# A change to a kernel

A Trainium2 kernel in raw Bass. Each change is traced through the code before it is run; then its result is given, and at the end why.

## The inputs

From the reference program:

~~~python
D_MODEL = 1024
BATCH = 1
SEQ = 256
DEPTH = 2
MEM_LEN = 256
HEAD_DIM = 64
ROPE_THETA = 500000.0
ROPE_DIM = HEAD_DIM // 4
NORM_EPS = 1e-5
POOL_WINDOWS = (2, 4, 8, 16)
POOL_GROUPS = 4
POOL_GROUP_DIM = D_MODEL // 16
POOL_DIM = POOL_GROUPS * POOL_GROUP_DIM
MOBA_HEADS = (D_MODEL - POOL_DIM) // HEAD_DIM
MOBA_DIM = MOBA_HEADS * HEAD_DIM
MOBA_BLOCK = 256
MOBA_TOPK = 3
MOBA_QC = 16
AB_IN = POOL_DIM + 3 * MOBA_DIM
NSA_HEADS = D_MODEL // HEAD_DIM
NSA_GROUPS = 4
NSA_HPG = NSA_HEADS // NSA_GROUPS
NSA_KV_DIM = NSA_GROUPS * HEAD_DIM
CMP_LEN = 32
CMP_STRIDE = 16
CMP_HIDDEN = 4 * HEAD_DIM
SLC_BLOCK = 64
SLC_TOPN = 16
WINDOW = 512
NSA_QC = 32
FORCE_SCORE = 1e4
C_IN = NSA_HEADS * HEAD_DIM + 6 * NSA_KV_DIM + 3 * NSA_HEADS
XA_HEADS = 4
XA_DIM = XA_HEADS * HEAD_DIM
D_FF = 2816
N_EXPERTS = 8
TOP_K = 2
D_FF_EXPERT = 3584
N_EVEN = (DEPTH + 1) // 2
N_ODD = DEPTH // 2
kernel_name = 'hybrid_pool_moba_nsa_moe_decoder'
~~~

The reference program's inputs, by name, type and shape:

~~~text
x: float32 [1, 256, 1024]
mem: float32 [1, 256, 1024]
positions: int32 [256]
norm_g: float32 [2, 3, 1024]
mem_g: float32 [1024]
final_g: float32 [1024]
w_in_ab: float32 [1, 1024, 2560]
pool_w: float32 [1, 4, 64, 64]
pool_scale: float32 [1, 256]
w_out_ab: float32 [1, 1024, 1024]
ffn_w_gate: float32 [1, 1024, 2816]
ffn_w_up: float32 [1, 1024, 2816]
ffn_w_down: float32 [1, 2816, 1024]
w_in_c: float32 [1, 1024, 2608]
cmp_pe_k: float32 [1, 32, 64]
cmp_pe_v: float32 [1, 32, 64]
cmp_k_w1: float32 [1, 2048, 256]
cmp_k_w2: float32 [1, 256, 64]
cmp_v_w1: float32 [1, 2048, 256]
cmp_v_w2: float32 [1, 256, 64]
w_out_c: float32 [1, 1024, 1024]
router_w: float32 [1, 1024, 8]
moe_w_gate: float32 [1, 8, 1024, 3584]
moe_w_up: float32 [1, 8, 1024, 3584]
moe_w_down: float32 [1, 8, 3584, 1024]
xa_wq: float32 [2, 1024, 256]
xa_wkv: float32 [2, 1024, 512]
xa_wo: float32 [2, 256, 1024]
~~~

## The kernel

This version passes the check below. Parts that the changes do not touch are left out, as marked.

~~~python
import math
from contextlib import ExitStack, contextmanager
import numpy as np
import concourse.bass as bass
from concourse import mybir
F32 = mybir.dt.float32
F32R = mybir.dt.float32r
BF16 = mybir.dt.bfloat16
I32 = mybir.dt.int32
U32 = mybir.dt.uint32
ALU = mybir.AluOpType
ACT = mybir.ActivationFunctionType
AX = mybir.AxisListType.X
P = 128
D = 1024
S = 256
TT = S // P
# ... lines 18 to 41 left out
RING = 7
SLOT = 4096
PARTS = 4
# ... lines 45 to 66 left out
    def value(self, sem):
        n = self.n.get(sem.name, 0)
        per = self.per.get(sem.name, 0)
        return n if self.i is None or not per else self.i * per + n
    def next(self, sem, k=1):
        self.n[sem.name] = self.n.get(sem.name, 0) + k
        return self.value(sem)
    @contextmanager
    def loop(self, eng, start, count, per):
        before = dict(self.n)
# ... lines 77 to 92 left out
def build(nc, x, mem, positions, norm_g, mem_g, final_g, w_in_ab, pool_w, pool_scale, w_out_ab,
# ... lines 94 to 97 left out
    with ctx:
        def sb(name, shape, dt=F32):
            return ctx.enter_context(nc.sbuf_tensor(name, shape, dt))
        def sem(name):
            return ctx.enter_context(nc.semaphore(name))
# ... lines 103 to 120 left out
        before = sb("before", [P, P], BF16)
# ... lines 122 to 143 left out
        eps = sb("eps", [P, 1])
        ss = sb("ss", [P, 2, TT])
        rms = sb("rms", [P, TT])
        rstd = sb("rstd", [P, TT])
        first_table = sb("first_table", [P, 1])
# ... lines 149 to 159 left out
        gap = sb("gap", [P, 4, TT])
# ... lines 161 to 169 left out
        def early(name, shape, dt=F32):
            return trunk.enter_context(nc.sbuf_tensor(name, shape, dt))
        turned_x = ExitStack()
        hT = turned_x.enter_context(nc.sbuf_tensor("hT", [P, KD, S], F32))
        turned_x.close()
        hT_hi = early("hT_hi", [P, KD, S], F32R)
        kvm = early("kvm", [P, 2, TT, KV_COLS])
# ... lines 177 to 191 left out
        u = early("u", [P, TT, U_COLS])
# ... lines 193 to 232 left out
        w_hi = sb("w_hi", [P, STAGES, PART], F32R)
# ... lines 234 to 254 left out
        first_weights = [sem(f"first_weights_{q}") for q in range(PARTS)]
        weights_used = sem("weights_used")
        act_turn_full, act_turn_done = sem("act_turn_full"), sem("act_turn_done")
        dve_turn_full, dve_turn_done = sem("dve_turn_full"), sem("dve_turn_done")
# ... lines 259 to 286 left out
        hi_ready, lo_ready = sem("hi_ready"), sem("lo_ready")
        part_used = sem("part_used")
        e_silu_ready, e_act_ready, e_turned = sem("e_silu_ready"), sem("e_act_ready"), sem("e_turned")
        a_hi_ready, a_lo_ready = sem("a_hi_ready"), sem("a_lo_ready")
        x_hi_ready, x_lo_ready = sem("x_hi_ready"), sem("x_lo_ready")
        silu_ready, act_ready = sem("silu_ready"), sem("act_ready")
        turned, aT_hi_ready, aT_lo_ready = sem("turned"), sem("aT_hi_ready"), sem("aT_lo_ready")
# ... lines 294 to 300 stand in the diff
        totals_full, totals_taken = sem("totals_full"), sem("totals_taken")
        selT_full, selT_ready = sem("selT_full"), sem("selT_ready")
# ... lines 303 to 310 left out
        last_added = sem("last_added")
        last_full = [sem(f"last_full_{c}") for c in range(2)]
# ... lines 313 to 319 stand in the diff
        def rows(w, r0, k):
            return w[bass.ds(r0, k * P), :].rearrange("(k p) n -> p k n", p=P)
# ... lines 322 to 338 left out
        MOE_FIRST = MID_FIRST + len(MID_UNITS)
        FIRST_BANKS = (2, 3, 0, 1)
        LAST = ESTEPS - 1
        FIRST_ORDER = [("g", 0), ("u", 0)]
# ... lines 343 to 346 left out
        FIRST_SLOTS = {ks: (MOE_FIRST + j) % RING for j, ks in enumerate(FIRST_ORDER)}
        LOOP_SLOTS = {ks: (MOE_FIRST + len(FIRST_ORDER) + j) % RING for j, ks in enumerate(LOOP_ORDER)}
        END_SLOT = (MOE_FIRST + len(FIRST_ORDER)) % RING
        FIRST_PARTS = PARTS * len(FIRST_ORDER)
        NPARTS = PARTS * len(LOOP_ORDER)
        SLOT_LOADS = {w: 16 * len(LOOP_ORDER) // RING for w in weights_ready}
        head_loads, mid_loads, trunk_loads = {}, {}, {}
        x_turned = {}
        def span(n):
            return min(KD, PART // n) * n
        def widths(n):
            flat = KD * n
            return [min(span(n), flat - at) for at in range(0, flat, span(n))]
# ... lines 360 to 416 left out
        def _(sp):
            t = Tally()
            def load(slot, dsts_srcs, depth):
                slot %= RING
                n = t.value(weights_used)
                if t.i is not None or n - depth + 2 > 0:
                    if t.i is not None or n >= depth:
                        sp.wait_ge(weights_used, n - depth + 2)
                t.next(weights_used)
                for dst, src in dsts_srcs(slot):
                    sp.dma_start(dst, src).then_inc(weights_ready[slot], 16)
# ... lines 428 to 435 left out
            def first_load():
                kind, w, at, n = HEAD_UNITS[0]
                for q in range(PARTS):
                    if q < 2:
                        half = slice(q * 512, (q + 1) * 512)
                        sp.dma_start(xs[:, :, half], x[0][:, half].rearrange("(t p) d -> p t d", p=P)).then_inc(x_loaded[q], 16)
                    sp.dma_start(slot_cols(0, n)[:, 2 * q:2 * q + 2, :],
# ... lines 443 to 451 left out
            for j, unit in enumerate(HEAD_UNITS):
                if j:
                    load(j, plain(unit), RING)
                if j == 2:
                    sp.dma_start(mem_x, mem[0].rearrange("(t p) d -> p t d", p=P)).then_inc(mem_loaded, 16)
                    with nc.allow_non_contiguous_dma(reason="small"):
                        sp.dma_start(pos_i[:, :], positions.rearrange("(t p) -> p t", p=P)).then_inc(small_loaded, 16)
                        for j in range(2):
                            sp.dma_start(pw[j * DH:(j + 1) * DH, :, :],
                                          pool_w[0].rearrange("(r j) c d -> j c r d", j=2)[j]).then_inc(small_loaded, 16)
                        sp.dma_start(rw[:, :, :], router_w[0].rearrange("(k p) e -> p k e", p=P)).then_inc(small_loaded, 16)
                        for v, w_ in enumerate((cmp_k_w2, cmp_v_w2)):
                            sp.dma_start(w2[:, v, :, :], w_[0].rearrange("(k p) d -> p k d", p=P)).then_inc(late_loaded, 16)
# ... lines 465 to 467 left out
            with t.loop(sp, 0, (FSTEPS - 1) // 2, {**per, weights_used: 4}) as i:
# ... lines 469 to 476 left out
            def ring_free(unit):
                if unit < RING:
                    sp.wait_ge(weights_used, t.value(weights_used) + unit - RING + 2)
                else:
                    sp.wait_ge(lo_ready, t.value(lo_ready) - PARTS * (RING - 1))
                t.next(lo_ready, PARTS)
            def expert(slot, kind, step, e):
# ... lines 484 to 491 left out
                sp.dma_start(dst, src).then_inc(weights_ready[slot], 16)
            for j, (kind, step) in enumerate(FIRST_ORDER):
                ring_free(j)
                expert(FIRST_SLOTS[kind, step], kind, step, 0)
            sp.wait_ge(routed, 1)
            n_loop = sp.value_load(rounds[0:1, 0:1], min_val=NE - 2, max_val=2 * NE - 2)
            with t.loop(sp, 0, n_loop, {lo_ready: NPARTS}) as it:
# ... lines 499 to 504 left out
            ring_free(RING)
            expert(END_SLOT, "d", LAST, NE - 1)
# ... lines 507 to 512 stand in the diff
            steps = [0]
            def step(ins):
                ins.then_inc(pool_step, 1)
                steps[0] += 1
                pool.wait_ge(pool_step, steps[0])
            step(pool.memset(zeros[:, :], 0.0))
            step(pool.memset(eps[:, :], EPS))
# ... lines 520 to 576 left out
            pool.wait_ge(routed, 1)
# ... lines 578 to 593 left out
                                            bass.IndirectOffsetOnAxis(ap=pair_row[:, j, tt:tt + 1], axis=0)).then_inc(pair_landed[j], 16)
            pool.wait_ge(pair_added, 2 * TT)
# ... lines 596 to 601 stand in the diff
            def clear():
                for full, done in ((act_turn_full, act_turn_done), (dve_turn_full, dve_turn_done), (pv_full, pv_done)):
# ... lines 604 to 699 left out
            def by_columns(hi_of, lo_of, bank_of, full, start, needs=None, insert=None, early=None):
# ... lines 701 to 703 left out
                for c in range(2):
                    b = [bank_of(tt, c) for tt in range(TT)]
                    for tt in range(TT):
# ... lines 707 to 710 left out
                        for k in range(2):
                            if c == tt == 0 and k == 1 and early is not None:
                                early()
# ... lines 714 to 725 left out
            def bank_free(full, done):
                if t.value(full):
                    pe.wait_ge(done, t.value(full))
                if full is dve_turn_full and y_turn.stand < t.value(xT_full):
                    turned_stand()
                    y_turn.stand = t.value(xT_full)
            def y_turn(blocks, bank=5):
                pe.wait_ge(heads_ready, t.next(heads_ready))
                if bank == 5:
                    bank_free(dve_turn_full, dve_turn_done)
# ... lines 736 to 751 left out
            def dve_turn(blocks, width=P, rows_=P):
                turn(blocks, dve_turn_full, dve_turn_done, 5, width, rows_)
# ... lines 754 to 778 left out
            def turn_probs(a, buf, is_causal, between=None, only=None, last=False):
                for tt, kc in blocks_of(is_causal)[slice(0, None) if only is None else only]:
# ... lines 781 to 792 left out
                    if by_dve(is_causal, tt, kc):
                        of_tile[dve_turn_done] = t.value(dve_turn_full)
# ... lines 795 to 817 left out
            def keep_going(bank, n):
                for _ in range(n):
                    pe.matmul(ps[:, bank, :], zeros[:, 0:DH].bitcast(BF16), zeros[:, :].bitcast(BF16), start=True, stop=True,
                              skip_group_check=True)
# ... lines 822 to 825 left out
            def second_k():
                pe.wait_ge(pv_done, t.value(pv_full))
                turn(keys_of(1), dve_turn_full, dve_turn_done, 7)
            def cross(layer, fresh):
# ... lines 830 to 835 left out
                keep_going(6, 10)
                x_turned[layer] = t.value(act_turn_full) + 1
                turn_probs(a, x_probs, False, lambda: keep_going(6, 3))
                y = t.value(xT_full)
                def turn_y(tt):
                    if layer == tt == 0:
                        keep_going(3, 3)
                    pe.wait_ge(heads_ready, t.next(heads_ready))
                    pe.wait_ge(act_turn_done, t.value(act_turn_full))
                    pe.wait_ge(dve_turn_done, t.value(dve_turn_full))
# ... lines 846 to 867 left out
            pe.wait_ge(consts_ready, 1)
            keep_going(6, 8)
# ... lines 870 to 875 stand in the diff
                project(512)
            pe.wait_ge(mem_loaded, 16)
# ... lines 878 to 984 left out
            gate_up(0, range(PARTS), fresh, lambda: turn_half(xs, 1, x_stands))
# ... lines 986 to 991 left out
            with t.loop(pe, 0, (FSTEPS - 3) // 2, {f_lo_ready: 12, f_part_used: 12, act_ready: 4, turned: 2}) as i:
                for s in range(2):
                    down(s)
                    gate_up(s + 2, range(PARTS))
            down(FSTEPS - 3)
            gate_up(FSTEPS - 1, range(PARTS))
# ... lines 998 to 1045 left out
            def compressed():
                pe.wait_ge(hid_ready, 1)
                bank_free(dve_turn_full, dve_turn_done)
# ... lines 1049 to 1056 left out
                mm.then_inc(dve_turn_full, 1)
                t.next(dve_turn_full)
            def cmp_scores():
                pe.wait_ge(cmp_kv_ready, 1)
                bank_free(dve_turn_full, dve_turn_done)
# ... lines 1062 to 1065 left out
                mm.then_inc(dve_turn_full, 1)
                t.next(dve_turn_full)
# ... lines 1068 to 1103 left out
            def nsa_turn_k(p):
                dve_turn(pairs_of((KS0 + p * P, KW0 + p * P)))
                k_stand[p] = t.value(dve_turn_full)
# ... lines 1107 to 1200 left out
            pe.wait_ge(rT_ready[0], 1)
            logits(0)
# ... lines 1203 to 1212 stand in the diff
            keep_going(7, 8)
            pe.wait_ge(members_ready, t.next(members_ready))
            b = 7
            pe.matmul(ps[:, b, 0:NE], before[:, :], member[:, 0, :], start=True, stop=True)
            pe.matmul(ps[:, b, NE:2 * NE], ones[:, :], member[:, 0, :], start=True, stop=False)
            pe.matmul(ps[:, b, NE:2 * NE], before[:, :], member[:, 1, :], start=False, stop=True).then_inc(dve_turn_full, 1)
            t.next(dve_turn_full)
            pe.matmul(ps[:, 6, 0:NE], ones[:, :], member[:, 0, :], start=True, stop=False)
            pe.matmul(ps[:, 6, 0:NE], ones[:, :], member[:, 1, :], start=False, stop=True).then_inc(totals_full, 1)
            keep_going(4, 4)
# ... lines 1223 to 1245 left out
            def part(terms, bnks, first_, last):
                pe.wait_ge(hi_ready, t.next(lo_ready))
                st = part.k % STAGES
                part.k += 1
                for (hi, lo, at), bnk in zip(terms, bnks):
                    w_h = w_hi[:, st, at:at + 512]
                    pe.matmul(ps[:, bnk, :], hi, w_h, start=first_ and (bnk != part.open), stop=False, skip_group_check=True)
# ... lines 1253 to 1257 left out
                mm.then_inc(part_used, 1)
                t.next(part_used)
            part.k = 0
            def e_wide(bnk, fresh=False, behind_first=None):
                for q in range(PARTS):
# ... lines 1263 to 1267 left out
                    part([(x_hi[:, 2 * q + n, :], x_lo[:, 2 * q + n, :], n * 512) for n in range(2)], (bnk, bnk),
                         q == 0, q == PARTS - 1)
            def e_down(first_, last):
                for q in range(PARTS):
                    part.open = None
                    part([(a_hi[:, q, :], a_lo[:, q, :], c * 512) for c in range(2)], (0, 1), first_ and q == 0,
                         last and q == PARTS - 1)
# ... lines 1275 to 1283 left out
            def expert(first_=False, last_=False):
                if not first_:
                    pe.wait_ge(x_hi_ready, t.value(gathered))
                    pe.wait_ge(x_lo_ready, t.value(gathered))
                for s in range(ESTEPS):
                    e_wide(4, first_ and s == 0, first_turn if first_ and s == 1 else None)
# ... lines 1290 to 1292 left out
                    if s or not first_:
                        pe.wait_ge(a_hi_ready, t.value(e_turned))
                        pe.wait_ge(a_lo_ready, t.value(e_turned))
                        if s == 1 and not first_:
                            pe.wait_ge(result_ready, t.next(result_ready))
                        e_down(s == 1, s == 0)
                    if s or not first_:
# ... lines 1300 to 1304 left out
            expert(first_=True)
            pe.wait_ge(routed, 1)
            n_loop = pe.value_load(rounds[0:1, 0:1], min_val=NE - 2, max_val=2 * NE - 2)
            with t.loop(pe, 0, n_loop, {lo_ready: NPARTS, part_used: NPARTS, e_act_ready: ESTEPS, e_turned: ESTEPS,
# ... lines 1309 to 1311 left out
            st = [(part.k + q) % STAGES for q in range(PARTS)]
            hi_at, lo_at = t.value(lo_ready), t.value(lo_ready)
            def last_down(c, first_terms):
                at = slice(c * 512, (c + 1) * 512)
                if first_terms:
                    pe.wait_ge(a_hi_ready, t.value(e_turned))
                    for q in range(PARTS):
                        pe.wait_ge(hi_ready, hi_at + q + 1)
                        pe.matmul(ps[:, c, :], a_hi[:, q, :], w_hi[:, st[q], at], start=False, stop=False, skip_group_check=True)
                    pe.wait_ge(a_lo_ready, t.value(e_turned))
                    for q in range(PARTS):
                        pe.matmul(ps[:, c, :], a_lo[:, q, :], w_hi[:, st[q], at], start=False, stop=False, skip_group_check=True)
                    return
                for q in range(PARTS):
                    pe.wait_ge(lo_ready, lo_at + q + 1)
                    mm = pe.matmul(ps[:, c, :], a_hi[:, q, :], w_lo[:, st[q], at], start=False, stop=(q == PARTS - 1),
# ... lines 1328 to 1346 left out
        def _(sc_):
            t = Tally()
            def step(ins):
                ins.then_inc(act_step, 1)
                sc_.wait_ge(act_step, t.next(act_step))
            def turned_block(dst, n=512, rows_=P, scale=1.0, bank=4):
                sc_.wait_ge(act_turn_full, t.next(act_turn_full))
                sc_.activation(dst, from_bank(bank, dst, n, rows_), ACT.Copy, scale=scale).then_inc(act_turn_done, 1)
# ... lines 1355 to 1357 left out
            def high(slot, q, width=PART, at=None):
# ... lines 1359 to 1362 left out
                sc_.activation(f_w_hi[:, high.k % F_STAGES, 0:width], ring[:, slot % RING, at:at + width],
                               ACT.Copy).then_inc(f_hi_ready, 1)
# ... lines 1365 to 1367 left out
            def pair_in(gain, k0, b):
                sc_.wait_ge(xT_full, t.next(xT_full))
                for n in range(2):
                    ins = sc_.activation(hT_hi[:, k0 + n, :], ps[:, b, n * S:(n + 1) * S], ACT.Copy, scale=gT[:, gain, k0 + n:k0 + n + 1])
# ... lines 1372 to 1397 left out
            def exps(a, buf, is_causal, between=None, scale=None, two_first=None, tts=range(TT)):
                for tt in tts:
# ... lines 1400 to 1407 left out
                    for c in range(4):
                        if tt == 0 and c == 2 and two_first is not None:
                            sc_.wait_ge(nmax_ready, 2 * a + 1)
                        ins = sc_.activation(pr[:, c, :], ps[:, 2 * tt + c // 2, c % 2 * keys:(c % 2 + 1) * keys], ACT.Exp,
                                             bias=nmax[:, a % 2, 4 * tt + c:4 * tt + c + 1],
                                             scale=1.0 if scale is None else scale[:, tt:tt + 1])
# ... lines 1414 to 1420 left out
            def y_high(ks, bank=5):
                sc_.wait_ge(xT_full, t.next(xT_full))
                sc_.activation(hT_hi[:, ks, :], ps[:, bank, :].rearrange("p (k s) -> p k s", k=2), ACT.Copy).then_inc(hT_hi_ready, 1)
            def k_stands(layer):
                sc_.wait_ge(act_turn_full, t.next(act_turn_full))
                sc_.activation(x_kT[layer], ps[:, 4, :].rearrange("p (j s) -> p j s", j=2), ACT.Copy, scale=SCALE).then_inc(act_turn_done, 1)
            def cross(layer, slot, then=None):
# ... lines 1428 to 1440 left out
                sc_.activation(x_qT[:, 0, :], ps[:, (c - 1) % 2, 0:S], ACT.Copy).then_inc(acc_free[0], 1)
# ... lines 1442 to 1448 left out
                for tt in range(TT):
                    sc_.wait_ge(xT_full, t.next(xT_full))
                    sc_.activation(hT_hi[:, 6:8, tt * P:(tt + 1) * P], ps[:, 4 + tt, 0:2 * P].rearrange("p (k s) -> p k s", k=2),
                                   ACT.Copy).then_inc(hT_hi_ready, 1)
# ... lines 1453 to 1494 left out
            sc_.activation(cos[:, :, :], red[:, 1], ACT.Sin, scale=-1.0, bias=half_pi[:, 0:1]).then_inc(tables_ready, 1)
# ... lines 1496 to 1529 left out
            sc_.activation(hT_hi[:, 0:2, :], u[:, 0:2, 0:S], ACT.Copy).then_inc(yT_hi_ready, 1)
# ... lines 1531 to 1559 left out
            def silus(s):
                for tt in range(TT):
                    sc_.activation(sgate[:, tt * FSTEP:(tt + 1) * FSTEP], ps[:, bank_of(s) + tt, 0:FSTEP], ACT.Silu,
                                   scale=rstd[:, tt:tt + 1]).then_inc(silu_ready, 1)
            def save_turned(s):
                sc_.wait_ge(turned, t.next(turned))
                sc_.activation(aT_hi[:, s % 2, :], ps[:, bank_of(s), :], ACT.Copy).then_inc(aT_hi_ready, 1)
            def next_up(s):
                high(up_slot(s), 0)
                save_turned(s - 1)
                for q in range(1, PARTS):
# ... lines 1571 to 1616 left out
            turned_block(qcT[2], scale=SCALE)
            turned_block(qcT[0], scale=SCALE)
            sc_.activation(first_table[:, :], half_pi[:, :], ACT.Exp)
            def gates():
                sc_.wait_ge(acc_free[0], 18)
                sc_.wait_ge(acc_free[1], 18)
                sc_.activation(sg[:, :, :], u[:, :, GL0:GL0 + 48], ACT.Tanh, scale=0.5).then_inc(gates_ready, 1)
# ... lines 1624 to 1626 left out
            def mlp_tanh():
                sc_.wait_ge(cube_ready, 1)
                sc_.activation(hid_rows, hid_cube, ACT.Tanh, scale=GELU_IN).then_inc(tanh_ready, 1)
            def cmp_exps():
                sc_.wait_ge(cmp_shifted, 1)
                sc_.activation(ec[:, :, :, :], sc[:, :, :, :], ACT.Exp).then_inc(cmp_exp, 1)
            def nsa_q(m):
                turned_block(nsa_qT[:, m, :, :].rearrange("p j s -> p (j s)"), scale=SCALE)
# ... lines 1635 to 1649 left out
            take(c_pieces(5, 0), rstd[:, 0:1])
# ... lines 1651 to 1702 left out
            for half in range(2):
                sc_.wait_ge(xT_full, t.value(xT_full) + 1)
                t.next(xT_full, 2)
                for n in range(2):
                    k = 4 * half + n
                    ins = sc_.activation(hT[:, k, :], ps[:, 4, n * S:(n + 1) * S], ACT.Copy, scale=gT[:, 5, k:k + 1])
# ... lines 1709 to 1716 stand in the diff
                        sc_.wait_ge(weights_ready[slot], t.next(weights_ready[slot], 16))
                    n = t.value(hi_ready)
                    if not isinstance(n, int) or n >= STAGES:
                        sc_.wait_ge(part_used, n - STAGES + 1)
                    sc_.activation(w_hi[:, high_e.k % STAGES, :], raw(slot, q), ACT.Copy).then_inc(hi_ready, 1)
                    t.next(hi_ready)
                    high_e.k += 1
            high_e.k = 0
            def scale_tokens(tt):
                sc_.wait_ge(tokens_gained, tt + 1)
                sc_.activation(h[:, tt, :], h[:, tt, :], ACT.Copy, scale=rstd[:, tt:tt + 1]).then_inc(tokens_ready, 1)
            def save_x():
                sc_.wait_ge(gathered, t.next(gathered))
                sc_.activation(x_hi[:, :, :].rearrange("p (b a) c -> p b (a c)", b=2), ps[:, 2:4, :], ACT.Copy).then_inc(x_hi_ready, 1)
            def save_down():
                sc_.activation(result[:, :].rearrange("p (c n) -> p c n", c=2), ps[:, 0:2, :], ACT.Copy).then_inc(result_ready, 1)
            def e_save_turned():
                sc_.wait_ge(e_turned, t.next(e_turned))
                sc_.activation(a_hi[:, :, :].rearrange("p a b -> p (a b)"), ps[:, 6, :], ACT.Copy).then_inc(a_hi_ready, 1)
            def expert(slots, first_=False, last_=False):
                for s in range(ESTEPS):
                    high_e(slots["g", s], range(2 if first_ and s == 0 else 0, PARTS))
                    if s or not first_:
                        e_save_turned()
                    if first_ and s in (1, 2):
                        scale_tokens(s - 1)
                    if s == 1 and not first_:
                        sc_.wait_ge(part_used, t.value(hi_ready) - PARTS)
                        save_down()
                    if s == 5 and last_:
                        sc_.wait_ge(selT_full, t.next(selT_full))
                        sc_.activation(selT[:, :], ps[:, 7, 0:S], ACT.Copy).then_inc(selT_ready, 1)
                    high_e(slots["u", s])
                    sc_.wait_ge(part_used, t.value(hi_ready) - PARTS)
                    sc_.activation(e_gate[:, :], ps[:, 4, :], ACT.Silu).then_inc(e_silu_ready, 1)
                    if s or not first_:
                        high_e(slots["d", s - 1 if s else LAST])
# ... lines 1754 to 1765 stand in the diff
            with t.loop(sc_, 0, n_loop, {**SLOT_LOADS, hi_ready: NPARTS, e_turned: ESTEPS, gathered: 1}) as it:
                expert(LOOP_SLOTS)
            expert(LOOP_SLOTS, last_=True)
            high_e(END_SLOT, range(3))
            e_save_turned()
            high_e(END_SLOT, (3,))
            sc_.activation(first_table[:, :], eps[:, :], ACT.Sqrt)
            for c in range(2):
                sc_.wait_ge(last_full[c], 1)
                sc_.activation(out_hi[:, c * 512:(c + 1) * 512], ps[:, c, :], ACT.Copy).then_inc(last_hi_ready, 1)
            for c in range(2):
                for tt in range(TT):
                    sc_.wait_ge(last_added, 2 * c + tt + 1)
                    half = slice(c * 512, (c + 1) * 512)
                    sc_.activation(result[:, half], xs[:, tt, half], ACT.Square, scale=D ** -0.5,
                                   accum_out=ss[:, c, tt:tt + 1]).then_inc(squared, 1)
                    sc_.wait_ge(squared, t.next(squared))
                    if c == 0:
# ... lines 1784 to 1795 stand in the diff
            def step(ins):
                ins.then_inc(dve_step, 1)
                ve.wait_ge(dve_step, t.next(dve_step))
            def turned_block(dst, n=512, scale=None):
                ve.wait_ge(dve_turn_full, t.next(dve_turn_full))
                if scale is None:
                    ins = ve.tensor_copy(dst, from_bank(5, dst, n))
                else:
                    ins = ve.tensor_scalar(dst, from_bank(5, dst, n), scale, None, ALU.mult)
# ... lines 1805 to 1825 left out
            def root(into=rstd):
                ve.wait_ge(rms_ready, t.next(rms_ready))
                ve.reciprocal(into[:, :], rms[:, :]).then_inc(rstd_ready, 1)
# ... lines 1829 to 1839 left out
            def add_x(tt, c, full, n):
                part = xs[:, tt, c * 512:(c + 1) * 512]
                ve.tensor_tensor(part, ps[:, acc(tt, full, n), :], part, ALU.add).then_inc(acc_free[tt], 1)
# ... lines 1843 to 1849 left out
            def project_in(slots, sizes, pieces, before_last=None):
                for j, (slot, n) in enumerate(zip(slots, sizes)):
                    if j == len(slots) - 2 and before_last is not None:
                        before_last()
                    for q, width in enumerate(widths(n)):
# ... lines 1855 to 1857 left out
                        if j and q == min(1, len(widths(n)) - 1):
                            take(pieces(j - 1, 1), rstd[:, 1:2], low.ended)
# ... lines 1860 to 1882 left out
            def turn_probs(to, is_causal, layer=None):
                for k, (tt, kc) in enumerate(blocks_of(is_causal)):
                    if by_dve(is_causal, tt, kc):
                        turned_block(to(slot_of(is_causal, k)))
                    elif not is_causal and tt == 0:
                        ve.wait_ge(act_turn_full, x_turned[layer])
# ... lines 1889 to 1894 left out
            def weighted(dst_of, gate_of=None, fresh=False, each=None, tts=range(TT), part=0):
                for tt in tts:
# ... lines 1897 to 1899 left out
                    step(ve.reciprocal(by, got[:, :, DH]))
# ... lines 1901 to 1913 left out
                    else:
                        ve.tensor_tensor(branch[part][:, tt], got, by, ALU.mult).then_inc(pv_done, 1)
                        ve.wait_ge(pv_done, t.value(pv_full))
                        step(ve.tensor_tensor(dst_of(tt), dst_of(tt), branch[part][:, tt], ALU.add))
            def rotate(rt, lo, hi, out_lo, out_hi, n):
# ... lines 1919 to 1926 left out
                step(ve.tensor_tensor(out_hi, r[2], r[3], ALU.add))
            def in_pairs(cols):
                return cols.rearrange("p (j b d) -> p b j d", j=2, b=2)
            def cross(layer, slot, then=None):
# ... lines 1931 to 1937 left out
                if layer == 0:
                    ve.wait_ge(dve_turn_full, t.next(dve_turn_full))
# ... lines 1940 to 1944 left out
                tops(3 + 9 * layer, False, rstd)
# ... lines 1946 to 1971 left out
            ve.reciprocal(counts[:, :], counts[:, :]).then_inc(counts_ready, 1)
# ... lines 1973 to 2118 left out
            def add_down(c, tt, full, n):
                ve.wait_ge(full, n)
                part = xs[:, tt, c * 512:(c + 1) * 512]
                ve.tensor_tensor(part, ps[:, 2 * tt + c, :], part, ALU.add).then_inc(ffn_added, 1)
# ... lines 2123 to 2161 left out
            def mlp_cube():
                ve.wait_ge(mlp_squared, 1)
                step(ve.tensor_scalar(hid_cube, hid_cube, GELU_CUBE, 1.0, ALU.mult, ALU.add))
                ve.tensor_tensor(hid_cube, ps[:, 7, 0:CMP_HID], hid_cube, ALU.mult).then_inc(cube_ready, 1)
            def mlp_gelu():
                ve.wait_ge(tanh_ready, 1)
                step(ve.tensor_scalar(hid_rows, hid_rows, 0.5, 0.5, ALU.mult, ALU.add))
                ve.tensor_tensor(hid_rows, ps[:, 7, 0:CMP_HID], hid_rows, ALU.mult).then_inc(gelu_ready, 1)
            def turned_hidden():
                ve.wait_ge(dve_turn_full, t.next(dve_turn_full))
# ... lines 2172 to 2181 left out
            def compressed():
                ve.wait_ge(dve_turn_full, t.next(dve_turn_full))
# ... lines 2184 to 2193 left out
            def cmp_copy():
                ve.wait_ge(dve_turn_full, t.next(dve_turn_full))
                ve.tensor_copy(cmp_sT[:, :, :].rearrange("p g s -> p (g s)"), ps[:, 5, :]).then_inc(dve_turn_done, 1)
                ve.wait_ge(dve_turn_done, t.value(dve_turn_full))
                ve.nop().then_inc(cmp_copied, 1)
            def cmp_add():
                ve.wait_ge(dve_turn_full, t.next(dve_turn_full))
                for tt in range(TT):
                    for p in range(2):
                        at = (2 * tt + p) * P
                        ins = ve.tensor_tensor(sc[:, tt, 8 * p:8 * (p + 1), :].rearrange("p (b h) n -> p b h n", b=2),
                                               ps[:, 5, at:at + P].rearrange("p (h r) -> p h r", h=4)[:, :, 0:2 * NCMP]
                                               .rearrange("p h (b n) -> p b h n", b=2),
                                               cmask[:, tt].unsqueeze(1).to_broadcast([P, 2, 4, NCMP]), ALU.add)
                ins.then_inc(dve_turn_done, 1)
                ve.wait_ge(dve_turn_done, t.value(dve_turn_full))
# ... lines 2210 to 2215 left out
            def cmp_weigh():
                flat = ec[:, :, :, :].rearrange("p t h n -> p (t h) n")
                ve.wait_ge(cmp_exp, 1)
                step(ve.tensor_reduce(cmx[:, 1, :], flat, AX, ALU.add))
                step(ve.tensor_scalar(cmx[:, 1, :], cmx[:, 1, :], 1e-30, None, ALU.max))
                step(ve.reciprocal(cmx[:, 2, :], cmx[:, 1, :]))
# ... lines 2222 to 2237 left out
            def cmp_result(p, tt):
# ... lines 2239 to 2242 left out
                else:
                    ins = ve.tensor_tensor(at, at, ps[:, 6 + tt, :], ALU.add)
# ... lines 2245 to 2247 left out
            take(c_pieces(5, 1), rstd[:, 1:2], in_parts)
# ... lines 2249 to 2322 left out
            for half in range(2):
                ve.wait_ge(xT_full, t.next(xT_full, 2))
                for n in range(2):
                    k = 4 * half + 2 + n
                    ins = ve.tensor_scalar(hT[:, k, :], ps[:, 5, n * S:(n + 1) * S], gT[:, 5, k:k + 1], None, ALU.mult)
                ins.then_inc(rT_ready[1], 1)
# ... lines 2329 to 2336 stand in the diff
            step(ins)
            for tt in range(TT):
                ins = ve.max_index(topi[:, tt, :], top[:, tt, :], ps[:, 6, tt * NE:(tt + 1) * NE])
# ... lines 2340 to 2342 left out
            ve.tensor_tensor(member[:, :, :], hot[:, 0], hot[:, 1], ALU.add).then_inc(members_ready, 1)
            root()
            step(ve.tensor_tensor(gap[:, 0, :], top[:, :, 1], top[:, :, 0], ALU.subtract))
            ve.tensor_tensor(gap[:, 0, :], gap[:, 0, :], rstd[:, :], ALU.mult).then_inc(gap_ready, 1)
            ve.wait_ge(dve_turn_full, t.next(dve_turn_full))
            step(ve.scalar_tensor_tensor(rank[:, :, 0:NE], ps[:, 7, 0:TT * NE].rearrange("p (t e) -> p t e", t=TT), 1.0,
                                         member[:, :, :], ALU.add, ALU.mult))
            for tt in range(TT):
                ins = ve.tensor_scalar(first_sel[:, tt, :], iota128, rank[:, tt, 0:1], rstd[:, tt:tt + 1], ALU.is_equal, ALU.mult)
            ins.then_inc(first_sel_ready, 1)
            ve.wait_ge(totals_full, 1)
            ve.tensor_reduce(most[:, 0:1], ps[:, 6, 0:NE], AX, ALU.max).then_inc(totals_taken, 1)
            ve.wait_ge(totals_taken, 1)
# ... lines 2356 to 2365 stand in the diff
                ve.wait_ge(routed, 1)
            def pair_rows():
                step(ve.tensor_scalar(most[:, 2:3], most[:, 1:2], float(P), P - 0.5, ALU.mult, ALU.add))
                step(ve.tensor_tensor(last_gate[:, :], hot[:, 0, :, NE - 1], gap[:, 2, :], ALU.mult))
                step(ve.tensor_tensor(earlier[:, 0, :], hot[:, 1, :, NE - 1], gap[:, 3, :], ALU.mult))
                step(ve.tensor_tensor(last_gate[:, :], last_gate[:, :], earlier[:, 0, :], ALU.add))
                step(ve.tensor_scalar(slot_row[:, :, :], rank[:, :, 0:NE], P + 0.5, float((NE - 1) * P), ALU.is_gt, ALU.mult))
                step(ve.tensor_tensor(slot_row[:, :, :], slot_row[:, :, :], rank[:, :, 0:NE], ALU.add))
                step(ve.scalar_tensor_tensor(slot_row[:, :, :], iota8.unsqueeze(1).to_broadcast([P, TT, NE]), float(P), slot_row[:, :, :],
                                             ALU.mult, ALU.add))
                step(ve.tensor_tensor(hot[:, :, :, :], hot[:, :, :, :], slot_row[:, :, :].unsqueeze(1).to_broadcast([P, 2, TT, NE]), ALU.mult))
                step(ve.tensor_reduce(pair_at[:, :, :], hot[:, :, :, :], AX, ALU.add))
                step(ve.tensor_scalar(pair_at[:, :, :], pair_at[:, :, :], -1.0, None, ALU.add))
                step(ve.tensor_scalar(earlier[:, :, :], pair_at[:, :, :], most[:, 2:3], None, ALU.is_lt))
                step(ve.tensor_tensor(pair_at[:, :, :], pair_at[:, :, :], earlier[:, :, :], ALU.mult))
                step(ve.tensor_tensor(pair_gate[:, :, :], gap[:, 2:4, :], earlier[:, :, :], ALU.mult))
# ... lines 2382 to 2386 left out
            def low_e(slot, parts=range(PARTS)):
                for q in parts:
                    ve.wait_ge(hi_ready, t.next(hi_ready))
                    st = low_e.k % STAGES
                    ve.tensor_tensor(w_lo[:, st, :], raw(slot, q), w_hi[:, st, :].bitcast(F32), ALU.subtract).then_inc(lo_ready, 1)
                    low_e.k += 1
            low_e.k = 0
# ... lines 2394 to 2401 left out
            def add_pair(j):
                ve.wait_ge(pair_landed[j], 16 * TT)
                for tt in range(TT):
                    ve.scalar_tensor_tensor(xs[:, tt, :], h[:, tt, :], pair_gate[:, j, tt:tt + 1], xs[:, tt, :],
                                            ALU.mult, ALU.add).then_inc(pair_added, 1)
            def expert(slots, it=0, first_=False, last_=False):
                for s in range(ESTEPS):
                    if first_ and s == 3:
# ... lines 2410 to 2416 stand in the diff
                        add_pair(s // 2 - 1)
                    if s == LAST - 2 and not last_:
                        choose(it + 1)
                    if s == LAST - 1 and not last_:
                        ve.wait_ge(row_of_full, t.next(row_of_full))
                        ve.tensor_copy(row_of[:, :], ps[:, 7, S:S + 1]).then_inc(row_of_ready, 1)
# ... lines 2423 to 2429 stand in the diff
                    save_x()
            low_e(FIRST_SLOTS["g", 0], range(1))
            for q in range(PARTS):
                ve.wait_ge(first_hi_ready, q + 1)
                for k in (2 * q, 2 * q + 1):
# ... lines 2435 to 2440 stand in the diff
                expert(LOOP_SLOTS, it + 1)
            expert(LOOP_SLOTS, last_=True)
            ve.wait_ge(pair_added, 2 * TT)
            low_e(END_SLOT, range(3))
            e_save_turned()
            low_e(END_SLOT, (3,))
            for c in range(2):
# ... lines 2448 to 2450 left out
                for tt in range(TT):
                    ve.wait_ge(last_scattered, 2 * c + tt + 1)
                    ve.scalar_tensor_tensor(xs[:, tt, half], ps[:, 2 + 2 * tt + c, :], last_gate[:, tt:tt + 1], xs[:, tt, half],
                                            ALU.mult, ALU.add).then_inc(last_added, 1)
            ve.wait_ge(gains_loaded, 16 * 2)
            for tt in range(TT):
                ve.wait_ge(rms_ready, t.next(rms_ready))
                ve.reciprocal(rstd[:, tt:tt + 1], rms[:, tt:tt + 1]).then_inc(last_rstd_ready, 1)
                ve.wait_ge(last_rstd_ready, tt + 1)
                ve.scalar_tensor_tensor(h[:, tt, 512:D], xs[:, tt, 512:D], rstd[:, tt:tt + 1], fin_g[:, 512:D], ALU.mult,
                                        ALU.mult).then_inc(out_ready[1], 1)
# ... lines 2462 to 2464 left out
def kernel(**inputs):
# ... lines 2466 to 2471 left out
    for name in _INS:
        a = _np.ascontiguousarray(inputs[name])
        arrays[f"in_{name}"] = a
        args.append(nc.dram_tensor(f"in_{name}", a.shape, _mybir.dt.from_np(a.dtype), kind="ExternalInput").ap())
# ... lines 2476 to 2479 left out
~~~

## The check

Each version is built for the chip and then run in the instruction-level simulator with its race detector on. The run must end, and the outputs must be finite and agree with the reference within bounds. A version can fail by a data race, a semaphore race, a deadlock, NaN or inf, wrong values, a read of memory that it has not written, or a refusal by the build. The simulator fills memory that was never written with NaN and refuses most reads of bytes that still belong to an earlier tile. The race detector takes semaphore waits and drains, with what follows from them, as order. Queue order serves between TensorE's matmuls and transposes, except in the row-tile case below; on another engine it does not order a compute instruction's write after an earlier compute instruction's read, whatever the distance. It also counts as data races, when nothing orders them, two engines on one PSUM bank and 32-partition quadrant, reads included; two matmuls from different row tiles of one tiling mode into one bank and quadrant; and two Pool instructions in which different Q7 cores both read or both write the same 16 partitions, the cores being counted from each operand's start partition. A wait on an engine's compute instruction covers its earlier compute instructions. Most reads of SBUF or PSUM bytes last written under another tensor's name are refused, padding included.

## Change 1, to the kernel above

~~~diff
--- before.py
+++ after.py
@@ -294,7 +294,7 @@
         f_hi_ready, f_lo_ready = sem("f_hi_ready"), sem("f_lo_ready")
         f_part_used = sem("f_part_used")
         ffn_added = sem("ffn_added")
-        gap_ready, gap_exp, members_ready, routed = sem("gap_ready"), sem("gap_exp"), sem("members_ready"), sem("routed")
+        gap_ready, gap_half_tanh, members_ready, routed = sem("gap_ready"), sem("gap_half_tanh"), sem("members_ready"), sem("routed")
         sel_ready, gathered = sem("sel_ready"), sem("gathered")
         first_sel_ready, first_full = sem("first_sel_ready"), sem("first_full")
         first_hi_ready, first_lo_ready = sem("first_hi_ready"), sem("first_lo_ready")
@@ -313,7 +313,7 @@
         last_hi_ready, last_lo_ready = sem("last_hi_ready"), sem("last_lo_ready")
         last_scattered = sem("last_scattered")
         gained, last_rstd_ready = sem("gained"), sem("last_rstd_ready")
-        out_ready = [sem("out_ready_act"), sem("out_ready_dve")]
+        out_ready = [sem("out_ready_act"), sem("out_ready_dve"), sem("out_ready_pool")]
         stored = sem("stored")
         def cols(w, c0, n):
             return w[:, c0:c0 + n].rearrange("(k p) n -> p k n", p=P)
@@ -507,6 +507,9 @@
             for tt in range(TT):
                 sp.wait_ge(out_ready[1], tt + 1)
                 sp.dma_start(out[0, tt * P:(tt + 1) * P, 512:D], h[:, tt, 512:D]).then_inc(stored, 16)
+                if tt == 0:
+                    sp.wait_ge(out_ready[2], 1)
+                    sp.dma_start(out[0, 0:P, 0:512], h[:, 0, 0:512]).then_inc(stored, 16)
             sp.wait_ge(stored, 16 * 2 * TT)
         @block.gpsimd
         def _(pool):
@@ -596,6 +599,9 @@
             for tt in range(TT):
                 pool.wait_ge(last_added, tt + 1)
                 pool.tensor_tensor(h[:, tt, 0:512], xs[:, tt, 0:512], fin_g[:, 0:512], ALU.mult).then_inc(gained, 1)
+            pool.wait_ge(gained, 1)
+            pool.wait_ge(last_rstd_ready, 1)
+            pool.tensor_scalar(h[:, 0, 0:512], h[:, 0, 0:512], rstd[:, 0:1], None, ALU.mult).then_inc(out_ready[2], 1)
         @block.tensor
         def _(pe):
             t = Tally()
@@ -870,6 +876,7 @@
             pe.wait_ge(gain_rows_loaded, 16 * 2)
             pe.transpose(ps[:, 3, 0:NGAINS], gain_rows[0:NGAINS, :], ident[0:NGAINS, 0:NGAINS]).then_inc(gain_rows_turned, 1)
             turn_x(0)
+            keep_going(1, 7)
             project(512, 0, after={0: lambda: turn_x(1), 2: turn_other_rows})
             pe.wait_ge(gT_ready, 1)
             for j in range(1, 4):
@@ -1203,10 +1210,8 @@
             pe.wait_ge(rT_ready[1], 1)
             turn_half(xs, 1, x_stands, False)
             logits(2)
-            keep_going(7, 2)
             pe.wait_ge(rT_ready[0], 2)
             logits(4)
-            keep_going(7, 2)
             pe.wait_ge(rT_ready[1], 2)
             logits(6).then_inc(dve_turn_full, 1)
             t.next(dve_turn_full)
@@ -1709,8 +1714,10 @@
                 ins.then_inc(rT_ready[0], 1)
                 squares(half)
             root()
-            sc_.wait_ge(gap_ready, t.next(gap_ready))
-            sc_.activation(gap[:, 1, :], gap[:, 0, :], ACT.Exp).then_inc(gap_exp, 1)
+            def gap_tanh():
+                sc_.activation(first_table[:, :], eps[:, :], ACT.Silu)
+                sc_.wait_ge(gap_ready, t.next(gap_ready))
+                sc_.activation(gap[:, 1, :], gap[:, 0, :], ACT.Tanh, scale=0.5).then_inc(gap_half_tanh, 1)
             def high_e(slot, parts=range(PARTS)):
                 for q in parts:
                     if q == 0:
@@ -1754,12 +1761,15 @@
                 if not last_:
                     save_x()
             t.n.update({w.name: trunk_loads[w.name] for w in weights_ready})
-            high_e(FIRST_SLOTS["g", 0], range(2))
+            high_e(FIRST_SLOTS["g", 0], range(1))
+            gap_tanh()
             for q in range(PARTS):
                 sc_.wait_ge(first_full, q + 1)
                 for k in (2 * q, 2 * q + 1):
                     ins = sc_.activation(x_hi[:, k, :], ps[:, FIRST_BANKS[q], (k % 2) * P:(k % 2 + 1) * P], ACT.Copy, scale=gT[:, 5, k:k + 1])
                 ins.then_inc(first_hi_ready, 1)
+                if q == 0:
+                    high_e(FIRST_SLOTS["g", 0], range(1, 2))
             expert(FIRST_SLOTS, first_=True)
             sc_.wait_ge(routed, 1)
             n_loop = sc_.value_load(rounds[0:1, 0:1], min_val=NE - 2, max_val=2 * NE - 2)
@@ -1784,12 +1794,11 @@
                         step(sc_.activation(ss[:, 0, tt:tt + 1], ss[:, 0, tt:tt + 1], ACT.Identity, bias=eps[:, 0:1]))
                     else:
                         sc_.activation(rms[:, tt:tt + 1], ss[:, 1, tt:tt + 1], ACT.Sqrt, bias=ss[:, 0, tt:tt + 1]).then_inc(rms_ready, 1)
-            for tt in range(TT):
-                sc_.wait_ge(gained, tt + 1)
-                sc_.wait_ge(last_rstd_ready, tt + 1)
-                sc_.activation(h[:, tt, 0:512], h[:, tt, 0:512], ACT.Copy, scale=rstd[:, tt:tt + 1]).then_inc(out_ready[0], 1)
-                sc_.wait_ge(out_ready[0], tt + 1)
-                sc_.dma_start(out[0, tt * P:(tt + 1) * P, 0:512], h[:, tt, 0:512]).then_inc(stored, 16)
+            sc_.wait_ge(gained, 2)
+            sc_.wait_ge(last_rstd_ready, 2)
+            sc_.activation(h[:, 1, 0:512], h[:, 1, 0:512], ACT.Copy, scale=rstd[:, 1:2]).then_inc(out_ready[0], 1)
+            sc_.wait_ge(out_ready[0], 1)
+            sc_.dma_start(out[0, P:2 * P, 0:512], h[:, 1, 0:512]).then_inc(stored, 16)
         @block.vector
         def _(ve):
             t = Tally()
@@ -2329,8 +2338,9 @@
                 if half == 0:
                     add_x(1, 1, f_part_used, parts)
             ve.wait_ge(gains_loaded, 16 * 2)
-            for tt in range(TT):
+            def gain_tokens(tt):
                 ve.tensor_tensor(h[:, tt, :], xs[:, tt, :], moe_g[:, :], ALU.mult).then_inc(tokens_gained, 1)
+            gain_tokens(0)
             ve.wait_ge(dve_turn_full, t.next(dve_turn_full))
             for tt in range(TT):
                 ins = ve.max(top[:, tt, :], ps[:, 6, tt * NE:(tt + 1) * NE])
@@ -2356,10 +2366,9 @@
             def rest_of_routing():
                 for j in range(1, 3):
                     step(ve.tensor_scalar(rank[:, :, j * NE:(j + 1) * NE], rank[:, :, 0:NE], -float(P * j), None, ALU.add))
-                ve.wait_ge(gap_exp, 1)
-                step(ve.tensor_scalar(gap[:, 2, :], gap[:, 1, :], 1.0, None, ALU.add))
-                step(ve.reciprocal(gap[:, 2, :], gap[:, 2, :]))
-                step(ve.tensor_tensor(gap[:, 3, :], gap[:, 1, :], gap[:, 2, :], ALU.mult))
+                ve.wait_ge(gap_half_tanh, 1)
+                ve.tensor_scalar(gap[:, 2, :], gap[:, 1, :], -0.5, 0.5, ALU.mult, ALU.add)
+                step(ve.tensor_scalar(gap[:, 3, :], gap[:, 1, :], 0.5, 0.5, ALU.mult, ALU.add))
                 step(ve.tensor_scalar(most[:, 1:2], most[:, 0:1], P + 0.5, float(NE), ALU.is_gt, ALU.mult))
                 step(ve.tensor_scalar(most[:, 1:2], most[:, 1:2], float(NE - 2), None, ALU.add))
                 ve.tensor_copy(rounds[:, :], most[:, 1:2]).then_inc(routed, 1)
@@ -2410,7 +2419,7 @@
                         rest_of_routing()
                     if first_ and s == 4:
                         pair_rows()
-                    low_e(slots["g", s], range(1 if first_ and s == 0 else 0, PARTS))
+                    low_e(slots["g", s], range((2, 1)[s] if first_ and s < 2 else 0, PARTS))
                     if s or not first_:
                         e_save_turned()
                     if last_ and s in (3, 5):
@@ -2423,7 +2432,12 @@
                     low_e(slots["u", s])
                     if s or not first_:
                         low_e(slots["d", s - 1 if s else LAST])
-                    ve.wait_ge(part_used, t.value(hi_ready) - (PARTS if s or not first_ else 0))
+                    early = PARTS
+                    if first_ and s == 0:
+                        gain_tokens(1)
+                        low_e(slots["g", 1], range(1))
+                        early = 1
+                    ve.wait_ge(part_used, t.value(hi_ready) - early)
                     ve.wait_ge(e_silu_ready, t.next(e_silu_ready))
                     ve.tensor_tensor(e_act[:, :], ps[:, 5, :], e_gate[:, :], ALU.mult).then_inc(e_act_ready, 1)
                 if not last_:
@@ -2435,6 +2449,8 @@
                     ins = ve.scalar_tensor_tensor(x_lo[:, k, :], ps[:, FIRST_BANKS[q], (k % 2) * P:(k % 2 + 1) * P], gT[:, 5, k:k + 1],
                                                   x_hi[:, k, :].bitcast(F32), ALU.mult, ALU.subtract)
                 ins.then_inc(first_lo_ready, 1)
+                if q == 0:
+                    low_e(FIRST_SLOTS["g", 0], range(1, 2))
             expert(FIRST_SLOTS, first_=True)
             n_loop = ve.value_load(rounds[0:1, 0:1], min_val=NE - 2, max_val=2 * NE - 2)
             with t.loop(ve, 0, n_loop, {hi_ready: NPARTS, e_silu_ready: ESTEPS, a_hi_ready: ESTEPS, x_hi_ready: 1, row_of_full: 1}) as it:
~~~

### Trace

1. The hunks in order.
 - The `gap_exp` semaphore becomes `gap_half_tanh`, and `out_ready` gains a third semaphore.
 - SP stores `h[:, 0, 0:512]` after `out_ready[2]`. Pool scales that block with `rstd[:, 0:1]`.
 - PE gains `keep_going(1, 7)` on PSUM bank 1 and loses two `keep_going(7, 2)` on bank 7.
 - ACT's Exp becomes a Silu into `first_table` plus a Tanh, issued after part 0 of the first expert weights. Part 1 is converted after x block 0.
 - ACT's final loop shrinks to token tile 1.
 - DVE splits `gain_tokens`, computes the gates from tanh, reorders `low_e`, and changes one `part_used` wait.

2. Names. `gap_half_tanh` is incremented by the Tanh and awaited by `ve.wait_ge(gap_half_tanh, 1)`. The only printed uses of `gap_exp` were the Exp and DVE's wait, and both are replaced. `out_ready[2]` has one increment, on Pool, and one wait, on SP.

3. Store count. SP issues two right-half stores and one left-half store, and ACT issues one: 4 × 16 = 64. The wait is `16 * 2 * TT` = 64, so the end closes on all four. The four destinations are distinct quarters of `out`.

4. Pool's scale. Does it read its input too early? `pool.wait_ge(gained, 1)` comes after both products are issued. Both increments come from Pool's own instructions, the first for tile 0, so value 1 means the tile 0 product is done. The Trainium skill's GPSIMD page says consecutive Pool instructions are no barrier between Q7 cores and asks for the semaphore wait when one reads what a different core wrote; the race detector wants an order here too, and the wait is there. All operands start at partition 0, so each core keeps its own 16 partitions.

5. The scalar `rstd[:, 0:1]` is written by DVE's reciprocal for tile 0, whose increment makes `last_rstd_ready` 1. The tile 1 reciprocal writes column 1 only. A `[P, 1]` fp32 scalar on SBUF data touches no PSUM. DVE writes `h[:, tt, 512:D]`, so the halves are disjoint. SP's DMA waits for Pool's completion.

6. ACT's tail waits `gained` 2 and `last_rstd_ready` 2, scales tile 1, waits `out_ready[0]` 1 and stores. Nothing of tile 0 remains on ACT. Could SP block a producer? While SP waits on `out_ready[2]`, Pool needs only `last_added` and `last_rstd_ready`, neither of which depends on SP there. No cycle.

7. `keep_going(1, 7)`. The matmuls read `zeros`, already used after `consts_ready`. They write bank 1 with `start=True`. Could another engine be reading bank 1? The printed neighbours are the gain transpose in bank 3 and turned x, whose banks are in left-out lines. Nothing printed places an ACT or DVE access to bank 1 there. A later accumulation by `project` follows in TensorE queue order. What remains open is only the unseen bank of `turn_x`.

8. Removing the two `keep_going(7, 2)` takes away no wait or increment. `logits(4)` and `logits(6)` keep their `rT_ready` waits. Bank 7's later rank matmuls still start with `start=True` after `members_ready`.

9. Gate arithmetic. With d = gap 0, the old gates were 1/(1+e^d) and e^d/(1+e^d). With T = tanh(d/2), the new ones are 0.5 − 0.5T and 0.5 + 0.5T. These are equal. The first new `tensor_scalar` has no step, but the second is stepped, and that wait covers the earlier DVE instruction. They write rows 2 and 3 and both read row 1, so neither needs the other. `pair_rows` reads them later.

10. The Silu on `eps` writes `first_table` `[P, 1]`, a scratch nobody reads. The source is a Pool memset from the start. The earlier Exp into `first_table` lies before many ACT waits that depend on later ACT work, such as the waits for the `rT_ready` chain or part uses, so it is complete.

11. Moving the gap wait behind part 0. `high_e(..., range(1))` waits `weights_ready` at q = 0 and has n = 0, so no `part_used` wait. It writes `w_hi` stage 0 before ACT has seen `gap_ready`. Do its bytes overlap anything PE still reads, `hT` in the logits for example? `w_hi` is its own `sb` tensor; the lines that would show a reuse of the trunk's space are left out. Trunk reads are otherwise behind the `xT_full` waits, since PE turns `xs` after DVE's additions, which follow `f_part_used`. No printed line shows an overlap with `hT`.

12. Can ACT now wait in a circle? `gap_ready` comes from DVE after `root()` and the logits. ACT's `rms_ready` and `rT_ready` increments precede `gap_tanh`. SP's load for part 0 depends on trunk progress through `ring_free(0)`, which needs nothing from the gap. No circle.

13. First parts. ACT order is g0 part 0, tanh, x block 0, g0 part 1, x blocks 1 to 3, then `range(2, PARTS)` inside the expert. `hi_ready` reaches 1, 2, 3, 4 for parts 0 to 3. DVE order is part 0, x_lo block 0, part 1, x_lo blocks 1 to 3, then `(2, 1)[0]` = 2, parts 2 and 3. The stage counters `high_e.k` and `low_e.k` agree. DVE's wait for `hi_ready` 2 follows ACT's `first_hi_ready` 1, so neither blocks the other.

14. Trip s = 0 on DVE. After u0 the count is 8. `gain_tokens(1)` runs, then `low_e(slots["g", 1], range(1))` waits `hi_ready` 9. Then `early = 1` gives a wait of 9 − 1 = 8 parts used, as before the change (8 − 0). Is `hi_ready` 9 reachable? ACT's Silu needs 4 parts used; then g1 part 0 needs 8 − STAGES + 1 parts used, at most 8. DVE has already given `lo_ready` 8, so PE can finish those parts. Reachable.

15. Trip s = 1 starts at `(2, 1)[1]` = 1, parts 1 to 3, then u1 and d0. The total is 20 and the wait 16, unchanged. s = 2, the last step and the loop rounds start at part 0 with `early = PARTS`. Buffer reuse: `w_lo` for part 8 is written after `hi_ready` 9, which ACT gave after part 8 − STAGES was used.

16. PE in s = 1 may run g1 part 0 before `e_act_ready`. That part writes bank 4, which ACT has read before it issues `hi_ready` 9. DVE still reads bank 5, a different bank.

17. Delayed `gain_tokens(1)`. Its readers are `scale_tokens(1)` at s = 2, which waits `tokens_gained` 2, and everything after `tokens_ready`. DVE issues it in s = 0 without needing ACT's s = 2. `xs` is next written by `add_pair`, after stepped DVE instructions at s = 3 and 4 that cover this read. The first gather goes through `first_sel` scaled by `rstd`, and x_hi applies `gT`, which does not suggest `h`; its PE operand lines are left out.

18. Weighing. Counts, stages, gate algebra and stores all close. The riskiest new access is Pool's in-place scale of `h[:, 0, 0:512]`, closed by `pool.wait_ge(gained, 1)` and `pool.wait_ge(last_rstd_ready, 1)`. What stays open is unseen: bank 1 near `turn_x`, and the placement of `w_hi`; either would give a data race. The forecast is that the version passes.

Verdict before the run: it passes the check (chance of passing: 82 in 100).

### Result

The version failed with a data race.

~~~text
RaceCondition: Single-core race (core 0)
WRITE(w_hi) without proper synchronization with prior op READ(hT) which is PE instruction #2653, but this WRITE is only synchronized with PE instructions through #2648.
Prior Instruction I-3573 :  PE Matmult out=[dt.float32@ps_set+3072:[[4096, 128], [1, 8]]] in=[dt.float32@rw_set+16:[[64, 128], [1, 8]], dt.float32@hT_set+512:[[2048, 128], [1, 128]]] start_tensor_calc=False stop_tensor_calc=False tile_size=(128, 128) tile_position=(0, 0) 
Current Instruction I-7015 : ACT Activation wait:S[weights_ready_1]>=144 out=[dt.float32r@w_hi_set:[[4096, 128], [1, 1024]]] in=[dt.float32@ring_set+4096:[[28672, 128], [1, 1024]], 0, 1, 0] func=ActivationFunctionType.Copy  update:S[hi_ready]++1
~~~

## Trying a fix

The message names ACT's write of `w_hi` stage 0 against PE #2653, which reads `rw` at +16 and `hT` at +512 into bank 6: the k = 2 product of `logits(2)`. ACT is covered only through PE #2648. So `w_hi` likely shares bytes with the closed `hT`. Before the change ACT first awaited `gap_ready`, which DVE gives after the `dve_turn_full` increment of `logits(6)`. The line `high_e(FIRST_SLOTS["g", 0], range(1))` now stands before `gap_tanh()`, so part 0 is written while logits still read. A repair can order part 0 after `logits(6)`, without waiting for the gap. PE's count, passed through `x_turned` as the cross layers already do, is that signal. Part 1 and later parts follow `gap_ready` and need nothing.

~~~diff
--- before.py
+++ after.py
@@ -1215,5 +1215,5 @@
             pe.wait_ge(rT_ready[1], 2)
             logits(6).then_inc(dve_turn_full, 1)
-            t.next(dve_turn_full)
+            x_turned["logits"] = t.next(dve_turn_full)
             keep_going(7, 8)
             pe.wait_ge(members_ready, t.next(members_ready))
@@ -1762,4 +1762,5 @@
                     save_x()
             t.n.update({w.name: trunk_loads[w.name] for w in weights_ready})
+            sc_.wait_ge(dve_turn_full, x_turned["logits"])
             high_e(FIRST_SLOTS["g", 0], range(1))
             gap_tanh()
~~~

The count is reached when the last logits product completes, which covers all of PE's `hT` reads and, through `rT_ready`, DVE's `hT` writes. ACT has given both `rT_ready[0]` increments by then, so no circle forms. PE's next `dve_turn_full` increment follows the counted ones. Risks: DVE work between its last `rT_ready[1]` and `gap_ready` is no longer covered for part 0, and a second race may stand behind the first. Both look small. Chance of passing: 85 in 100.

The patched version passed the check.

The run confirms that ordering part 0 after `logits(6)` removes the race, and that no second fault stood behind it in the check; nothing was run on a chip. The patch cures the fault. It gives up only the overlap of part 0 with the logits; part 0 still goes ahead of the gap wait. No other printed place needs the same mend. No hunk was tested alone, `keep_going(1, 7)` included.

## Why change 1 failed

`turned_x.close()` frees the bytes of `hT` for later tensors while the router still has to read them, so only waits protect those reads. The lines that place `w_hi` are left out; the message shows that it shares bytes with `hT`. Before the change, `gap_ready` did so for ACT through DVE's wait on `dve_turn_full`.

One count covers all the logits, because the Trainium skill's tensor engine page says that matmuls complete in program order. Its overview page calls unsynchronised access to one memory a real hazard. A chip could thus read weights in place of `hT` and route wrongly, if ACT gets there first (not run).

The trace in hindsight. Step 11 went wrong. It asked the right question, whether `w_hi` overlaps `hT` in the logits, then closed with "No printed line shows an overlap with `hT`" and leaned on "its own `sb` tensor", which does not show separate bytes. The printed `turned_x.close()` directly after `hT`'s allocation shows that its space is open to later tensors. Its remark that trunk reads are "behind the `xT_full` waits" does not reach the logits: the printed order is `turn_half(xs, 1, x_stands, False)`, then `logits(2)`, so those waits reach no further than the transposes and do not cover the logits that follow.

Step 12 tested the move only for deadlock, not for the order that was lost. Step 18 did list `w_hi`'s placement as a possible race but ranked Pool's scale as riskier. The other suspicion, bank 1 in step 7, stands unchanged in the patched version, and the check did not object.

To carry over. When a write moves ahead of a semaphore wait, list every earlier read or write which that wait ordered, directly or through other engines, including accesses to a tensor whose stack was closed early and whose bytes the written tensor may share.
